# A change to a kernel

A Trainium2 kernel in raw Bass. Each change is traced through the code before it is run; then its result is given, and at the end why.

## The inputs

From the reference program:

~~~python
D_MODEL = 2048
BATCH = 1
SEQ = 256
DEPTH = 1
N_MEM = 256
D_MIX = D_MODEL
GROUP_W = D_MIX // 4
GLA_HEADS = 4
GLA_DV = GROUP_W // GLA_HEADS
GLA_DK = GLA_DV // 2
GLA_QK = GLA_HEADS * GLA_DK
GLA_V = GLA_HEADS * GLA_DV
GLA_RANK = 16
GLA_GATE_NORM = 16.0
GLA_CHUNK = 64
FNET_GROUPS = 4
FNET_CH = GROUP_W // FNET_GROUPS
HY_W = GROUP_W
HY_ORDER = 2
HY_BANDS = 16
HY_EMB = 2 * HY_BANDS + 1
HY_FFN = 64
HY_DECAY_SLOW = -math.log(1e-2) / 1.5
HY_DECAY_FAST = -math.log(1e-2) / 0.3
SC_W = GROUP_W
SHORT_W = 3
IN_SPLITS = (GLA_QK, GLA_QK, GLA_V, GLA_V, 2 * GLA_RANK, GROUP_W, 3 * HY_W, 3 * SC_W)
D_IN = 2 * GLA_QK + 2 * GLA_V + 2 * GLA_RANK + GROUP_W + 3 * HY_W + 3 * SC_W
XA_HEADS = 4
XA_HD = D_MODEL // XA_HEADS
D_FF = ((8 * D_MODEL // 3 + 255) // 256) * 256
EPS = 1e-6
DEPTH_2 = 2
CHUNK = 64
Q_BLOCK = 128
N_A = DEPTH_2 // 2
N_B = DEPTH_2 - N_A
CONV_E = D_MODEL
CONV_WIDTH = 31
DIFF_HEADS = 8
DIFF_HEAD_DIM = 128
DIFF_V = DIFF_HEADS * 2 * DIFF_HEAD_DIM
def setup_inputs(seed=0):
    out = dict(first_inputs(seed))
    for name, value in second_inputs(seed + 1).items():
        if name != "x":
            out[name + "_2"] = value
    return out
def setup_inputs(seed=0):
    import zlib
    import numpy as np
    out = dict(_drawn_inputs(seed))
    spreads = {}
    factors = {'gla_gk_b': 4.565,
     'gla_norm_g': 8.0,
     'hy_ffn_b1': 8.0,
     'hy_ffn_b2': 7.66,
     'hy_sin_freq': 8.0,
     'grp_norm_g': 3.203,
     'mem_norm_g': 8.0,
     'a_norm_g_2': 4.831,
     'a_dw_b_2': 2.892,
     'a_ln_g_2': 6.014,
     'a_ln_b_2': 6.394,
     'kv_norm_g_2': 5.857,
     'k_norm_g_2': 8.0,
     'b_norm_g_2': 6.071,
     'b_q_norm_g_2': 8.0,
     'b_subln_g_2': 8.0}
    for name, (base, spread) in spreads.items():
        noise = np.random.default_rng([zlib.crc32(name.encode()), seed]).standard_normal(out[name].shape)
        drawn = base * np.exp(spread * noise) if base else spread * noise
        out[name] = __import__('jax').numpy.asarray(drawn.astype(out[name].dtype))
    for name, factor in factors.items():
        out[name] = (out[name] * factor).astype(out[name].dtype)
    return out
~~~

## The kernel

This version passes the check below. Parts that the changes do not touch are left out, as marked.

~~~python
import math
import numpy as np
import concourse.bass as bass
from concourse import mybir
F32 = mybir.dt.float32
F32R = mybir.dt.float32r
U32 = mybir.dt.uint32
AF = mybir.ActivationFunctionType
AL = mybir.AluOpType
AX = mybir.AxisListType
P = 128
T = 256
# ... lines 13 to 23 left out
GAINS = [
# ... lines 25 to 27 left out
    ("grp", "grp_norm_g", 12, 1, 33), ("kn", "k_norm_g_2", 1, 1, 45), ("qn", "b_q_norm_g_2", 1, 1, 46),
# ... lines 29 to 32 left out
class Signals:
# ... lines 34 to 36 left out
        if kind not in self.sems:
            self.sems[kind] = self.nc.alloc_semaphore(kind)
        return self.sems[kind]
    def done(self, kind, *key, by=1):
        self.count[kind] = self.count.get(kind, 0) + by
        if self.counting:
            assert not key or (kind,) + key not in self.at, (kind, key)
            self.at[(kind,) + key] = self.count[kind]
        return self.sem(kind), by
    def landed(self, kind, *key):
        return self.done(kind, *key, by=16)
    def of(self, kind, *key):
        return self.sem(kind), 1 if self.counting else self.at[(kind,) + key]
# ... lines 50 to 61 left out
    def wait_ge(self, sem, value):
        if self.seen.get(sem.name, 0) < value:
            self.seen[sem.name] = value
            self.e.wait_ge(sem, value)
# ... lines 66 to 71 left out
    def tensor_copy(self, o, i):
        return self.e.tensor_copy(o, i)
    def tensor_tensor(self, o, a, b, op):
        return self.e.tensor_tensor(o, a, b, op)
# ... lines 76 to 95 left out
class Ring:
    def __init__(self, signals, banks):
        self.signals, self.banks, self.held, self.at = signals, banks, [], {}
    def take(self, key, freed_by):
        n = len(self.held)
        self.held.append(freed_by)
        self.at[key] = n % len(self.banks)
        free = self.held[n - len(self.banks)] if n >= len(self.banks) else None
        return self.ap(key), self.signals.of(*free) if free else (self.signals.sem("w_used"), 0)
    def ap(self, key):
        return self.banks[self.at.get(key, 0)]
# ... lines 107 to 114 left out
def build_program(nc, I, C, out):
    S = Signals(nc)
    done, landed, of, now = S.done, S.landed, S.of, S.now
# ... lines 118 to 146 left out
    FH, ODD = at("FH", AR + 54.5, [2, 2, 128]), at("ODD", AR + 40, [2, 512])
    W3 = at("W3", AR + 26, [2048])
    DEC = at("DEC", AR + 58, [1024])
    WIN = [at("WIN0", AR + 62, [1024]), at("WIN1", AR + 2, [1024])]
    EHI, ELO = at("EHI", AR + 44, [2, T], F32R), at("ELO", AR + 46, [2, T], F32R)
    HF, ED = at("HF", AR + 66, [2, 1024]), at("ED", AR + 74, [2, 1024])
# ... lines 153 to 164 left out
    QE, KD = [at(f"QE{d}", AR + 20 + d * 10, [512]) for d in range(2)], [at(f"KD{d}", AR + 22 + d * 10, [512]) for d in range(2)]
    KN = [at(f"KN{d}", AR + 24 + d * 10, [512]) for d in range(2)]
# ... lines 167 to 190 left out
    SWAP = {"xk": (at("TK", AR + 72, [1024]), None), "xq": (at("TQ", AR + 12, [1024]), at("BQ", AR + 8, [1024])),
             "dk": (at("TDK", AR + 64, [1024]), at("BDK", AR + 68, [1024])),
# ... lines 193 to 200 left out
    SWAPS += [("dk", i) for i in range(4)] + [("dq", 0)]
# ... lines 202 to 216 left out
    pa, pb = Ring(S, banks[4:6]), Ring(S, banks[6:8])
# ... lines 218 to 244 left out
    def plan(name, by, W, c0, w=512, r0=0, kt=16, order=None):
        number[name] = len(chunks)
        W = I[W]
        W = W[0] if len(W.shape) == 3 else W
        chunks.append((by, W, c0, w, r0, kt, order or list(range(0, kt, 4 if w == 512 else 16))))
    for name, by, c0, w in (("g", "act", 1024, 512), ("scb", "act", 3616, 512), ("hy0", "act", 2080, 512),
                            ("hy1", "act", 2592, 512), ("hy2", "act", 3104, 512), ("scc", "act", 4128, 512),
# ... lines 252 to 273 left out
    for i in range(4):
        plan(("co", i), "act", "a_w_out_2", i * 512)
    for i in range(4):
        plan(("dk", i), "dve", "w_kv_2", i * 512)
# ... lines 278 to 285 left out
    TOGETHER = {("mo", 0): ("mo", 1), ("co", 0): ("co", 1)}
    pieces, halves, line, ends = [], [], [], {}
    def plan_pieces(names):
        for m in range(len(chunks[number[names[0]]][6])):
            for name in names:
# ... lines 291 to 293 left out
                src = W[r0 + k * P:r0 + (k + per) * P, c0:c0 + w].rearrange("(k p) c -> p k c", p=P)
# ... lines 295 to 298 left out
                pieces.append((src, per, w))
# ... lines 300 to 304 left out
    POOL_LO = (ends["ca", 0] + 4, ends["co", 1])
# ... lines 306 to 325 left out
        return of("evict_" + by, number[name])
    def evict(name):
        by = chunks[number[name]][0]
        return done("evict_" + by, number[name])
    def mixslice(i):
        return MIX[:, :, i * 512:(i + 1) * 512]
    def nat(buf):
        return lambda t, k: buf[:, t, k * P:(k + 1) * P]
    def heads(ap, c=128):
        return ap.rearrange("p (h c) -> p h c", c=c)
    def ch(ap):
        return ap.rearrange("p (n c) -> p n c", c=64)
    def in_turn(a, b):
        return [(n, j) for j0 in range(0, 8, 2) for n in (a, b) for j in (j0, j0 + 1)]
    behind = {}
    def put(name, j, *steps):
        behind.setdefault((name, j), []).extend(steps)
    def put_each(name, j, steps):
        for n, step in enumerate(steps):
            if step:
                put(name, j + n, step)
    def ahead(h):
        return min(h + min(3, h // 2), len(halves) - 1)
    put("g", -1, ("x1T", 0))
    put_each("g", 0, [("x1T", k) for k in range(2, 16, 2)])
    put("g", 7, ("sine", 1))
    put("scb", 0, ("sarg", 1), ("decay", 0))
    put("scb", 1, ("sin", 1))
    put("scb", 2, ("sine", 2))
    put("scb", 3, ("sarg", 2), ("x1sq", 0))
    put("scb", 4, ("sin", 2), ("window", 0, 0))
    put("scb", 5, ("window", 0, 1), ("x1sq", 1), ("filter", 0, 0))
    put("scb", 6, ("hf", 0, 0), ("filter", 0, 1))
    put("scb", 7, ("hf", 0, 1), ("g_out",), ("decay", 1))
    put("hy0", 0, ("ED", 0, 0), ("ED", 0, 1), ("window", 1, 0))
# ... lines 361 to 376 stand in the diff
    put("sch", 2, ("fold", 1, 0))
    put("sch", 4, ("fold", 1, 1))
    put("sch", 7, ("back", 1, 0))
    put_each("qk", 0, [("back", 1, 1), ("norm", 2), ("rdiag",), ("rows",)])
    put("qk", 2, ("normed", 2))
    put_each("qk", 6, [("norm", 3), ("normed", 3)])
    put("lr", 0, ("qkT", 0), ("qkT", 1))
    gla_slots = [("v", j) for j in range(8)] + [("fnet", j) for j in range(8)] + in_turn(("mo", 0), ("mo", 1))
    for n, *steps in ((0, ("gates", 0)), (1, ("gln", 0)), (2, ("gmin", 0)), (3, ("gcum", 0)), (4, ("dargs", 0), ("gates", 1)),
# ... lines 386 to 392 stand in the diff
                      (19, ("fnet_copy", 2), ("fnet_copy", 3), ("fnet2", 2), ("fnet2", 3)),
                      (20, ("fnet3",), ("norm", 1)), (21, ("glao",)),
                      (22, ("normed", 1), ("gla_sq", 0), ("gla_sq", 1), ("mixT", 4)),
                      (23, ("gla_sum", 0), ("gla_sum", 1), ("mixT", 6)),
                      (24, ("gla_scale", 0)), (25, ("gla_scale", 1)), (26, ("mixT", 0)), (27, ("mixT", 2)), (28, ("mem",))):
        put(*gla_slots[n], *steps)
    put(("mo", 0), -1, ("mixT", 10))
    put(("mo", 2), 1, ("memsq",))
    put_each(("mo", 2), 2, [("memT", k) for k in range(0, 12, 2)])
    put_each(("mo", 3), 0, [("memT", 12), ("memT", 14)])
    put(("mo", 3), 2, ("lambda",))
    put(("mo", 3), 6, ("spread",))
    for i in range(4):
        put(("xkv", i), -1, ("swap", "x2", i))
        put_each(("xkv", i), 4, [("x2T", 4 * i), ("x2T", 4 * i + 2)])
    for i in range(4):
        put(("xkv", i + 1), 3, ("swap", "xk", i))
    for h in range(3):
        n, m = ("xq", h + 1), ("xq", h + 2) if h < 2 else ("xo", 0)
        put(n, -1, ("swap", "xq", h))
        put(n, 4, ("qxT", h))
        put(n, 5, ("att", h))
        put(n, 7, ("attT", h))
        put_each(m, 1, [("atto", h, 0), ("atto", h, 1)])
    put(("xo", 0), 0, ("qxT", 3))
    put_each(("xo", 0), 1, [("att", 3), ("attT", 3)])
    put_each(("xo", 0), 3, [("atto", 3, 0), ("atto", 3, 1)])
    for i in range(4):
        n = ("xo", i + 1) if i < 3 else ("gate", 0)
        put(n, -1, ("swap", "x3", i))
        put_each(n, 4, [("x3T", 4 * i), ("x3T", 4 * i + 2)])
    for i in range(11):
        n = ("down", 0, 0) if i == 5 else ("down", 6, 0) if i == 10 else ("gate", i + 1)
        put(n, -1, ("swap", "ff", i))
        put(n, 5, ("ffT", i))
    for i in range(4):
        n = ("down", 6, i + 1) if i < 3 else ("cb", 0)
        put(n, -1, ("swap", "x4", i))
        put_each(n, 4, [("x4T", 4 * i), ("x4T", 4 * i + 2)])
    put_each(("cb", 0), 2, [("x4scale", 0), ("x4scale", 1), ("x4sq", 0), ("x4sq", 1), ("x4r",)])
    conv_slots = [(n, i) for i in range(4) for n in ("cb", "ca")] + [("cz", i) for i in range(4)]
    conv_slots = [(n, j) for n in conv_slots for j in range(8)]
    START, PACE = 18, 9.1
    def conv_put(slot, *steps):
        put(*conv_slots[int(slot)], *steps)
    def pair_end(q):
        return START + 0.5 + PACE * (q + 1)
    for i in range(4):
        conv_put(16 * i + 18, ("yT", i))
    conv_put(START, ("tap0", 0), ("tap0", 1))
    for q in range(8):
        for piece in range(8):
            conv_put(START + 0.5 + PACE * (q + piece / 8), ("taps", q, piece))
        conv_put(pair_end(q), ("centre", q) if q > 1 else ("copy", q))
        if q < 6:
            conv_put(max(pair_end(q) + 1, 16 * ((q + 2) // 2) + 18), ("tap0", q + 2))
    conv_put(pair_end(1) + 1, ("provisional",))
    conv_put(pair_end(1) + 2, ("centre", 0), ("centre", 1))
    conv_put(pair_end(1) + 4, ("square", 0), ("square", 1), ("add", 1))
    for q in range(2, 7):
        conv_put(pair_end(q) + 1, ("square", q))
        conv_put(pair_end(q) + 2, ("add", q))
    for i in range(3):
        conv_put(8 * i + 73, ("zT", i))
    conv_put(88, ("stats_part",))
    conv_put(91, ("square", 7), ("stats",))
    conv_put(92, ("spread_rstd",), ("statsT",))
    out_slots = conv_slots + in_turn(("co", 0), ("co", 1))
    def out_put(slot, *steps):
        put(*out_slots[slot], *steps)
    out_put(93, ("normal", 0), ("silu_y", 0))
    out_put(94, ("normal", 1), ("gate_z", 0), ("y_hi", 0), ("y_lo", 0))
    out_put(95, ("silu_y", 1), ("gate_z", 1), ("y_hi", 1), ("y_lo", 1))
    out_put(97, ("zT", 3))
    out_put(96, ("normal", 2))
    for q in range(2, 8):
# ... lines 469 to 475 stand in the diff
    put_each(("dk", 0), 6, [("x5bT", 12), ("x5bT", 14)])
    put(("dk", 2), 0, ("mask",))
    for i in range(4):
        n = ("dk", i + 1) if i < 3 else ("dv", 0)
        put(n, -1, ("swap", "dk", i))
        put(n, 4, ("dkT", i))
    diff_slots = [(("dq", i), j) for i in range(4) for j in range(8)] + [(("dz", i), j) for i in range(4) for j in range(8)]
    diff_slots += [(("do", 0), j) for j in range(8)]
    def diff_put(slot, *steps):
        put(*diff_slots[slot], *steps)
    for i in range(4):
        diff_put((11, 20, 26, 35)[i], ("dqT", i))
    put(("dq", 1), -1, ("swap", "dq", 0))
    for n in range(16):
        s = 12 + 3 * n
        for lag, what in ((7, "dscale"), (6, "dsquare"), (5, "do"), (4, "dcopy"), (3, "dt"), (2, "dp"), (1, "dexp"), (0, "ds")):
            if what != "ds":
                diff_put(s + lag, (what, n))
        diff_put(s, ("ds", n))
    for h in range(8):
        s = (44, 47, 50, 53, 59, 62, 66, 68)[h]
        diff_put(s - 1, ("gated", h))
        diff_put(s, ("oT", h))
    def move(e, stage, i, blocks):
        turned, home = SWAP[stage][0], blocks_home(stage, i)
        e.wait_ge(*of("swapped", stage, i))
        if i and stage in ("x2", "x3", "x4", "x5"):
            e.wait_ge(*of("T_lo", "x5b" if stage == "x5" else stage, 4 * i - 2))
        for b in blocks:
            for q in range(4):
                to = home[32 * q:32 * q + 32, :].rearrange("p (t b n) -> p b t n", t=2, b=4)[:, b]
                e.dma_start(to, turned[32 * b:32 * b + 32, q * T:(q + 1) * T].rearrange("p (t n) -> p t n", t=2)) \
# ... lines 508 to 520 stand in the diff
            for q in range(2):
                turn((stage, k0 + 2 * q), (event, k0 + 2 * q), lambda t, j: buf[:, t, (2 * q + j) * P:(2 * q + j + 1) * P])
        def filters(o, t):
# ... lines 524 to 534 stand in the diff
            for part, ring, kind in ((0, pa, "pa"), (1, pb, "pb")):
                for t in range(2):
                    b, free = ring.take(("spectrum", o, part, t), ("spectrum", o, part))
                    e.wait_ge(*free)
                    i = e.matmul(b[:, :], FH[:, t, part, :], ED[:, t, part * 512:(part + 1) * 512], True, True)
                i.then_inc(*done(kind, ("spectrum", o, part)))
        def fold(o, a):
            ring, kind = (pa, "pa") if a == 0 else (pb, "pb")
            e.wait_ge(*(of("short", 0, 2) if o == 0 else of("back", 0, 1)))
            for j in (a, 2 + a):
                b, free = ring.take(("fold", o, j), ("fold", o, a))
                e.wait_ge(*free)
                for t in range(2):
                    i = e.matmul(b[:, :], FD[:, t, j * 128:(j + 1) * 128], mixslice(2)[:, t, :], t == 0, t == 1)
                i.then_inc(*done(kind, ("fold", o, j)))
        def back(o, t):
            b, free = pb.take(("back", o, t), ("back", o, t))
            e.wait_ge(*free)
            for a in range(2):
                e.wait_ge(*of("product", o, a))
            e.wait_ge(*of("d_t", 2))
            for j in range(4):
                i = e.matmul(b[:, :], IDF[:, j, t * P:(t + 1) * P], Y[:, j, :], j == 0, j == 3)
            i.then_inc(*done("pb", ("back", o, t)))
        def gates(d):
            b, free = pa.take(("gates", d), ("gate_min", d))
            e.wait_ge(*free)
            e.wait_ge(*of("d_gk", 2))
            e.wait_ge(*evicted("lr"))
            for p_ in range(2):
                i = e.matmul(b[:, p_ * T:(p_ + 1) * T], GKW[0:32, d, p_ * P:(p_ + 1) * P], LRT[0:32, :], True, True)
            i.then_inc(*done("pa", ("gates", d)))
        def scores(d):
            e.wait_ge(*of("decayed", d, "ks"))
            for par in range(2):
                b, free = pa.take(("scores", d, par), ("score", d, par))
                e.wait_ge(*free)
                r = slice(par * 64, par * 64 + 64)
                for h in (par, 2 + par):
                    for c in range(4):
                        o = slice((c % 2) * 64, (c % 2) * 64 + 64)
                        src = slice((h // 2) * T + c * 64, (h // 2) * T + c * 64 + 64)
                        n = ((h // 2) * 2 + c // 2) * 64
                        i = e.matmul(b[o, n:n + 64], KS[d][r, src], QS[d][r, src], True, True)
                i.then_inc(*done("pa", ("scores", d, par)))
        def states(d):
            order = (0, 1, 2) if d == 0 else (3, 2, 1)
            e.wait_ge(*of("kn", d))
            e.wait_ge(*evicted("v"))
            for par in range(2):
                b, free = pb.take(("states", d, par), ("state", d))
                e.wait_ge(*free)
                for h in range(4):
                    for n, c in enumerate(order):
                        if c % 2 == par:
                            r, o = slice(par * 64, par * 64 + 64), slice((h % 2) * 64, (h % 2) * 64 + 64)
                            m = (h // 2) * T + (n // 2) * P
                            i = e.matmul(b[o, m:m + P], KN[d][r, (c // 2) * T + h * 64:(c // 2) * T + (h + 1) * 64],
                                         VV[r, c // 2, h * 128:(h + 1) * 128], True, True)
                i.then_inc(*done("pb", ("states", d, par)))
        def gla_out():
# ... lines 596 to 598 left out
            for s in range(2):
                b, free = pb.take(("glao", s), ("gla_scaled", s))
                e.wait_ge(*free)
                for h in range(4):
                    for c in (2 * s, 2 * s + 1):
                        half = slice((c % 2) * 64, (c % 2) * 64 + 64)
                        hp = slice((h % 2) * 64, (h % 2) * 64 + 64)
                        o = b[half, h * 128:(h + 1) * 128]
                        n = (h % 2) * T + ((h // 2) * 2 + c // 2) * 64
                        src = slice((h // 2) * T + c * 64, (h // 2) * T + c * 64 + 64)
                        groups[s][c % 2].append((c % 2, o, SCORE[half, n:n + 64], VV[half, c // 2, h * 128:(h + 1) * 128]))
                        if c > 0:
                            groups[s][h % 2].append((c % 2, o, QE[0][hp, src], STATE[0][hp, h // 2, c - 1, :]))
                        if c < 3:
                            groups[s][h % 2].append((c % 2, o, QE[1][hp, src], STATE[1][hp, h // 2, 2 - c, :]))
# ... lines 614 to 625 left out
        def fnet1(g):
            b, free = pa.take(("fnet1", g), ("fnet1", g))
# ... lines 628 to 632 left out
        def fnet2(g):
            buf = MIX[:, g % 2, 512:1024]
            if g == 0:
                for s in range(2):
                    fb, free = pb.take(("fy", s), ("fnet", s))
# ... lines 638 to 644 left out
        def attend(h):
            b, free = pa.take(("att", h), ("att_exp", h))
# ... lines 647 to 655 left out
        def attend_out(h, q):
            k = 4 * h + 2 * q
            b, free = pb.take(("atto", k), ("T_lo", "xo", k))
# ... lines 659 to 666 left out
        def sums(b, groups):
            for n, srcs in enumerate(groups):
                for t in range(2):
                    for k, src in enumerate(srcs):
                        i = e.matmul(b[:, 2 * n + t:2 * n + t + 1], src[:, t * P:(t + 1) * P], ONE[:, 0:1], k == 0, k == 1)
            return i
        def stats_part():
            b, free = pa.take(("stats_part",), ("stats_part", 0))
# ... lines 675 to 677 left out
        def stats():
            b, free = pa.take(("stats",), ("variance", 2))
# ... lines 680 to 683 left out
        def stats_spread():
            b, free = pb.take(("statsT",), ("normalised", 7))
# ... lines 686 to 691 left out
            pb.take(("y",), ("T_lo", "y", 10))
        def diff_scores(n):
            h, t = n // 2, n % 2
            nk = P * (t + 1)
            b, free = pa.take(("ds", n), ("diff_exp", n))
# ... lines 697 to 706 left out
        def diff_turn(n):
            t = n % 2
            b, free = pa.take(("dt", n), ("diff_T", n))
# ... lines 710 to 714 left out
        def diff_out(n):
            h, t = n // 2, n % 2
            b, free = pb.take(("do", n), ("diff_o", n))
# ... lines 718 to 723 left out
        def step(what, *a):
            k = a[0] if a else None
            if what == "sine":
                b, free = pa.take(("sine", k), ("sine", k))
                e.wait_ge(*free)
                if k == 1:
                    e.wait_ge(*of("d_f", 2))
                    i = e.matmul(b[0:64, 0:T], W1[0:33, :], FT[0:33, :], True, True)
                else:
                    e.wait_ge(*of("sine", 1))
                    i = e.matmul(b[0:64, 0:T], W2[0:64, :], S1[0:64, :], True, True)
                i.then_inc(*done("pa", ("sine", k)))
            elif what == "spread":
                b, free = pa.take(("spread",), ("lambda", "all"))
                e.wait_ge(*free)
                e.wait_ge(*of("lambda", "one"))
                e.wait_ge(*of("ones", 0))
                e.matmul(b[:, 0:1], ONE[0:1, :], lam[0:1, 3:4], True, True).then_inc(*done("pa", ("spread",)))
            elif what == "filter":
                filters(*a)
            elif what == "spectrum":
                spectrum(k)
            elif what == "fold":
                fold(*a)
            elif what == "back":
                back(*a)
            elif what == "qkT":
                e.wait_ge(*of("d_id", 0))
                e.wait_ge(*evicted("qk"))
                turn(("qkT", k), ("qkT", k), lambda s, p_: QK[:, s, (2 * k + p_) * P:(2 * k + p_ + 1) * P])
            elif what == "rows":
                b, free = pa.take(("rows",), ("rows", 0))
                e.wait_ge(*free)
                e.wait_ge(*of("rows_diag", 0))
                for t in range(2):
                    i = e.matmul(b[:, t * P:(t + 1) * P], ONE[:, :], RDIAG[:, t, :], True, True)
                i.then_inc(*done("pa", ("rows",)))
            elif what == "gates":
# ... lines 762 to 768 stand in the diff
                states(k)
            elif what == "glao":
                gla_out()
            elif what == "fnet1":
                fnet1(k)
            elif what == "fnet2":
                fnet2(k)
            elif what == "mixT":
                e.wait_ge(*(of("gla_o", 1) if k < 4 else of("normed", k // 4)))
                turn_nat("mix", k, MIX)
            elif what == "qxT" and k == 3:
                e.wait_ge(*evicted(("xq", k)))
                turn_pair("qxT", 4 * k, "qxT", NT)
            elif what == "att":
                attend(k)
            elif what == "attT":
                e.wait_ge(*of("att_p", k))
                turn(("attT", k), ("att_T", k), lambda t, mt: EX[:, t * T + mt * P:t * T + (mt + 1) * P])
            elif what == "atto":
                attend_out(*a)
            elif what == "yT":
                e.wait_ge(*evicted(("ca", k)))
                turn_pair("yT", 4 * k, "yT", TB)
            elif what == "zT":
                e.wait_ge(*evicted(("cz", k)))
                turn_pair("zT", 4 * k, "zT", TB)
            elif what == "tap0":
                pb.take(("taps", k), ("copied", k) if k < 2 else ("centred", k))
            elif what == "provisional":
                b, free = pa.take(("provisional",), ("provisional", 0))
                e.wait_ge(*free)
                e.wait_ge(*of("copied", 1))
                for n in range(4):
                    i = e.matmul(b[:, 0:T], ONE[:, :], CV[:, n, :], n == 0, n == 3)
                i.then_inc(*done("pa", ("provisional",)))
# ... lines 804 to 834 left out
        def operand(name):
# ... lines 836 to 850 left out
            if kind == "co":
                return (Chi, Clo), "y"
            if kind in ("dk", "dv"):
# ... lines 854 to 909 left out
    def act_program(engine):
        e = Engine(engine)
        def t_hi(stage, k, ring, kind, key):
            b, n = flat(LAID[stage][:, k:k + 2, :]) if stage in LAID else ring.ap(key), split_slot(stage, k)
            hi = EHI if (stage, k) == ("mix", 8) else SPLIT[stage][0]
            e.wait_ge(*(of(f"d_{stage}T{k // 4}", 0) if stage in LAID else of(kind, key)))
# ... lines 916 to 947 left out
        def evict_chunk(name):
# ... lines 949 to 955 left out
            elif kind in ("hy0", "hy1", "hy2", "scc"):
                n = ("hy0", "hy1", "hy2", "scc").index(kind)
                e.wait_ge(*(of("short", n - 1, 2) if n else of("window", 1, 1)))
# ... lines 959 to 997 left out
            elif kind == "co":
                evict_squares(name, "x5", i)
            elif kind == "dk":
                evict_head_squares(name, i, of("swapped", "dk", i - 1) if i else full(("co", 3)))
            elif kind == "dv":
                evict_copy(name, lambda h: DV[:, h, i * 512:(i + 1) * 512], scale=rd)
            elif kind == "dq":
                evict_head_squares(name, i, of("pa", ("dqT", 4 * i - 2)) if i > 1 else of("swapped", *(("dq", 0) if i else ("dk", 3))))
# ... lines 1006 to 1008 left out
        def gate_logs(d):
            b = pa.ap(("gates", d))
            e.wait_ge(*of("pa", ("gates", d)))
            if d:
                e.wait_ge(*of("decay_exp", 0, "dk"))
            for p_ in range(2):
                s = slice(p_ * T, (p_ + 1) * T)
                i = e.activation(BB[:, s], b[:, s], AF.Abs, bias=gain("gkb", 2 * d + p_))
# ... lines 1017 to 1022 left out
        def decay_exps(d):
# ... lines 1024 to 1030 left out
            e.activation(KD[d][:, :], KD[d][:, :], AF.Exp, scale=1 / 16).then_inc(*done("decay_exp", d, "kd"))
            e.activation(QE[d][:, :], BB[:, :], AF.Exp, scale=1 / 16).then_inc(*done("decay_exp", d, "qe"))
            e.activation(DK[:, d, :, :], BB[:, :].rearrange("p (a n c) -> p a n c", a=2, c=64)[:, :, :, end], AF.Exp, scale=1 / 16) \
                .then_inc(*done("decay_exp", d, "dk"))
# ... lines 1035 to 1057 left out
        def step(what, *a):
# ... lines 1059 to 1082 left out
            elif what == "window":
# ... lines 1084 to 1086 left out
                if k:
                    e.wait_ge(*of("filter", 0, t, 1))
                elif t:
                    e.wait_ge(*of("T_lo", "x1", 14))
                e.activation(WIN[t][:, :], DEC[:, :], AF.Exp, scale=ALT[:, t, 64:65]).then_inc(*done("window", k, t))
            elif what == "odd":
                if k:
                    e.wait_ge(*of("spectrum", 0, 1))
                for part, ring, kind in ((0, pa, "pa"), (1, pb, "pb")):
                    e.wait_ge(*of(kind, ("spectrum", k, part)))
                    e.activation(ODD[:, part, :], ring.ap(("spectrum", k, part, 1))[:, :]).then_inc(*done("odd", k, part))
            elif what == "norm":
# ... lines 1099 to 1101 left out
                elif k == 3:
                    e.wait_ge(*of("short", 3, 3))
# ... lines 1104 to 1129 left out
            elif what == "mixT":
# ... lines 1131 to 1240 left out
        e.wait_ge(*of("half", 0))
# ... lines 1242 to 1257 left out
    def dve_program(engine):
        e = Engine(engine)
        def t_lo(stage, k, ring, key):
            b, n = flat(LAID[stage][:, k:k + 2, :]) if stage in LAID else ring.ap(key), split_slot(stage, k)
# ... lines 1262 to 1280 left out
        def swap(stage, i):
# ... lines 1282 to 1285 left out
            home_free = {("xq", 0): full(("xkv", 7)), ("dk", 0): full(("co", 3)), ("dq", 0): full(("dv", 3)),
# ... lines 1287 to 1289 left out
            made = {"ff": "up", "xk": "xkv", "xq": "xq", "dk": "dk", "dq": "dq"}
            e.wait_ge(*(evicted((made[stage], i)) if stage in made else of("x_add", stage, i, 1)))
            for t in range(2):
                a = {"ff": AC, "xk": NT, "xq": NT, "dk": ND, "dq": ND}[stage][:, t, :] if stage in made else X[:, t, i * 512:(i + 1) * 512]
# ... lines 1294 to 1314 left out
        def clear_edges(i):
            e.wait_ge(*(of("short", i - 1, 2) if i else of("ED", 1, 1)))
            e.memset(UP[0:1, 0, :], 0.0)
            e.memset(UN[:, 1, :], 0.0).then_inc(*done("edge", i))
        def evict_chunk(name):
# ... lines 1320 to 1322 left out
            if kind in ("hy0", "hy1", "hy2"):
# ... lines 1324 to 1365 left out
                e.wait_ge(*evicted(("cb", i)))
                e.wait_ge(*full(name))
                e.stt(TB[:, 0, :], ps[0], ra[:, 0:1], TB[:, 0, :], AL.mult, AL.mult)
                e.stt(TB[:, 1, :], ps[1], ra[:, 1:2], TB[:, 1, :], AL.mult, AL.mult).then_inc(*evict(name))
            elif kind == "co":
                e.wait_ge(*of("x4_scaled", 1))
                add_x(name, "x5", i)
            elif kind in ("dk", "dq"):
                head_norm(name)
            elif kind == "dv" and i == 3:
                e.wait_ge(*of("d_g1", 0))
                e.tensor_scalar(sg, GC[:, 1, 47:49], 1.0 - LAM_INIT, AL.mult).then_inc(*done("sg", 0))
            elif kind == "do":
                c = slice(i * 512, (i + 1) * 512)
                e.wait_ge(*of("x_add", "x5", 3, 1))
                e.wait_ge(*full(name))
                e.tensor_tensor(X[:, 0, c], ps[0], X[:, 0, c], AL.add).then_inc(*done("fin", i))
                e.tensor_tensor(X[:, 1, c], ps[1], X[:, 1, c], AL.add).then_inc(*evict(name))
        def sine(k):
            b, o, s = pa.ap(("sine", k))[0:64, 0:T], (S1, S2)[k - 1][0:64, :], S3[0:64, :]
            e.wait_ge(*of("d_g1", 0))
            e.wait_ge(*of("pa", ("sine", k)))
            e.tensor_scalar(o, b, (HB1, HB2)[k - 1], AL.add, HFQ, AL.mult).then_inc(*done("sine_step"))
            e.wait_ge(*now("sine_step"))
            e.tensor_scalar(s, o, 1.0 / (2 * math.pi), AL.mult, MAGIC, AL.add).then_inc(*done("sine_step"))
            e.wait_ge(*now("sine_step"))
            e.tensor_scalar(s, s, -MAGIC, AL.add).then_inc(*done("sine_step"))
            for c in (C1, C2, C3):
                e.wait_ge(*now("sine_step"))
                e.stt(o, s, -c, o, AL.mult, AL.add).then_inc(*done("sine_step"))
            e.wait_ge(*now("sine_step"))
            e.tensor_scalar(o, o, 3.1415925, AL.min, -3.1415925, AL.max).then_inc(*done("sine_arg", k))
        def filters(o, t):
            if o:
                e.wait_ge(*of("ED", 0, 1))
# ... lines 1401 to 1408 stand in the diff
                e.memset(HF[0:1, 0, 512:1024], 0.0).then_inc(*done("HF_edge", o))
        def filter_sums(o, t):
            if o:
                e.wait_ge(*of("pb", ("spectrum", 0, 1)))
            e.wait_ge(*of("filter", o, t, 1))
            e.wait_ge(*of("HF_edge", o))
            e.tensor_tensor(ED[:, t, 0:512], HF[:, t, 0:512], HF[:, t, 512:1024], AL.add).then_inc(*done("ED_step"))
            if t == 0:
                e.wait_ge(*now("ED_step"))
                e.wait_ge(*of("d_sk", o))
                e.tensor_tensor(ED[0:1, 0, 0:512], ED[0:1, 0, 0:512], TMP[0:1, 0:512], AL.add)
            e.tensor_tensor(ED[:, t, 512:1024], HF[:, t, 0:512], HF[:, t, 512:1024], AL.subtract).then_inc(*done("ED", o, t))
        def combine(o):
            for part, ring, kind in ((0, pa, "pa"), (1, pb, "pb")):
                even, odd = ring.ap(("spectrum", o, part, 0))[:, :], ODD[:, part, :]
                e.wait_ge(*of("odd", o, part))
                e.tensor_tensor(HS[:, o, 2 * part, :], even, odd, AL.add)
                a, b = (even, odd) if part == 0 else (odd, even)
                e.tensor_tensor(HS[:, o, 2 * part + 1, :], a, b, AL.subtract).then_inc(*done("spectrum", o, part))
        def short(i, s):
            dst = (mixslice(2), HX[:, 0, :, :], HX[:, 1, :, :], mixslice(1))[i]
            def wb(j):
                return CWB[:, j, :].unsqueeze(1).to_broadcast([P, 2, 512])
            if s == 0:
                e.wait_ge(*evicted(("hy0", "hy1", "hy2", "sch")[i]))
                e.wait_ge(*of("d_cw", i))
                e.tensor_tensor(dst, U[:, :, :], wb(1), AL.mult)
                e.wait_ge(*of("edge", i))
                e.wait_ge(*of("d_u", i, 4))
                e.tensor_tensor(UP[:, :, :], UP[:, :, :], wb(0), AL.mult).then_inc(*done("short", i, 0))
            elif s == 1:
                e.tensor_tensor(UN[:, :, :], UN[:, :, :], wb(2), AL.mult)
                e.wait_ge(*of("short", i, 0))
                e.tensor_tensor(dst, dst, UP[:, :, :], AL.add).then_inc(*done("short", i, 1))
            else:
                e.wait_ge(*of("short", i, 1))
                e.tensor_tensor(dst, dst, UN[:, :, :], AL.add).then_inc(*done("short", i, 2))
                if i == 3:
                    e.wait_ge(*of("short", 3, 2))
                    e.wait_ge(*evicted("scb"))
                    e.tensor_tensor(mixslice(3), mixslice(1), mixslice(3), AL.mult).then_inc(*done("short", 3, 3))
        def fold(o, a):
            ring, kind = (pa, "pa") if a == 0 else (pb, "pb")
            br, bi = ring.ap(("fold", o, a)), ring.ap(("fold", o, 2 + a))
            re, im = HS[:, o, a, :], HS[:, o, 2 + a, :]
            yr, yi = Y[:, a, :], Y[:, 2 + a, :]
            e.wait_ge(*of("spectrum", 1, 1))
            if o or a:
                e.wait_ge(*of("product", o if a else 0, 0 if a else 1))
            else:
                e.wait_ge(*of("ED", 1, 1))
# ... lines 1460 to 1468 left out
        def back(o, t):
            e.wait_ge(*of("short", 1 + o, 2))
            e.wait_ge(*of("pb", ("back", o, t)))
            e.tensor_tensor(mixslice(2)[:, t, :], pb.ap(("back", o, t))[:, :], HX[:, o, t, :], AL.mult).then_inc(*done("back", o, t))
        def gate_minima(d):
# ... lines 1474 to 1477 left out
            for p_ in range(2):
                s = slice(p_ * T, (p_ + 1) * T)
                i = e.tensor_scalar(LG[:, s], b[:, s], gain("gkb", 2 * d + p_), AL.add, 0.0, AL.min)
# ... lines 1481 to 1496 left out
        def decay_args(d):
# ... lines 1498 to 1503 left out
            e.tensor_tensor(ch(KD[d][:, :]), spread(end), B, AL.subtract).then_inc(*done("decay_arg", d, "kd"))
        def decayed(d, part):
            for what, o, i in ((("qs", QS, 0), ("ks", KS, 1)), (("kd", KD, 1), ("qe", QE, 0)))[part]:
# ... lines 1507 to 1516 left out
        def states(d):
            order = (0, 1, 2) if d == 0 else (3, 2, 1)
            for par in range(2):
                e.wait_ge(*of("pb", ("states", d, par)))
            e.wait_ge(*of("decay_exp", d, "dk"))
            for p_ in range(2):
                for i, c in enumerate(order):
                    u = pb.ap(("states", d, c % 2))[:, p_ * T + (i // 2) * P:p_ * T + (i // 2 + 1) * P]
                    kind = ("state", d) if p_ and i == 2 else ("state_step",)
                    if i == 0:
                        e.tensor_copy(STATE[d][:, p_, 0, :], u).then_inc(*done(*kind))
                    else:
                        e.wait_ge(*now("state_step"))
                        e.stt(STATE[d][:, p_, i, :], STATE[d][:, p_, i - 1, :], DK[:, d, p_, c:c + 1], u, AL.mult, AL.add) \
# ... lines 1531 to 1598 left out
        def step(what, *a):
# ... lines 1600 to 1613 left out
                e.wait_ge(*of("lambda", "difference"))
                e.tensor_scalar(lam[0:1, 3:4], lam[0:1, 2:3], LAM_INIT, AL.add).then_inc(*done("lambda", "one"))
            elif what == "spread":
                e.wait_ge(*of("pa", ("spread",)))
                e.tensor_scalar(LAM[:, 0:1], pa.ap(("spread",))[:, 0:1], -1.0, AL.mult).then_inc(*done("lambda", "all"))
            elif what == "hf":
                filters(*a)
            elif what == "ED":
                filter_sums(*a)
            elif what == "combine":
                combine(k)
            elif what == "short":
                short(*a)
            elif what == "fold":
                fold(*a)
            elif what == "back":
                back(*a)
            elif what == "normed":
                r, o = cols(("r", ("group", k)), 2), mixslice(k)
                e.wait_ge(*of("rstd", ("group", k)))
                e.tensor_scalar(o[:, 0, :], o[:, 0, :], r[:, 0:1], AL.mult)
                e.tensor_scalar(o[:, 1, :], o[:, 1, :], r[:, 1:2], AL.mult).then_inc(*done("normed", k))
            elif what == "rdiag":
                r = cols(("r", "x1"), 2)
                e.wait_ge(*of("pb", ("back", 1, 1)))
                e.wait_ge(*of("rstd", "x1"))
                e.wait_ge(*of("d_id", 0))
                e.tensor_scalar(RDIAG[:, 0, :], IDN[:, :], r[:, 0:1], AL.mult)
                e.tensor_scalar(RDIAG[:, 1, :], IDN[:, :], r[:, 1:2], AL.mult).then_inc(*done("rows_diag", 0))
            elif what == "gmin":
                gate_minima(k)
            elif what == "gcum":
                gate_sums(k)
            elif what == "dargs":
                decay_args(k)
# ... lines 1649 to 1656 stand in the diff
                states(k)
            elif what == "gla_sum":
                gla_sum(k)
            elif what == "gla_scale":
                gla_scale(k)
            elif what == "fnet_copy":
                e.wait_ge(*(of("normed", 3) if k < 2 else of("pb", ("fy", k - 2))))
                e.wait_ge(*of("pa", ("fnet1", k)))
                e.tensor_copy(MIX[:, k % 2, 512:1024], pa.ap(("fnet1", k))[:, :]).then_inc(*done("fnet1", k))
            elif what == "mixT":
                e.wait_ge(*of("d_g1", 0))
                t_lo("mix", k, pa, ("mix", k))
            elif what == "memT":
                t_lo("mem", k, pa, ("mem", k))
            elif what == "x2T":
                moved_lo("x2", k)
            elif what == "qxT":
                if k < 3:
                    for landed_blocks in landing("xq", k):
                        e.wait_ge(*landed_blocks)
                for q in (4 * k, 4 * k + 2):
                    if k < 3:
                        e.tensor_copy(by_block(QX[:, q, :]), moved("xq", q))
                        e.tensor_copy(by_block(QX[:, q + 1, :]), moved("xq", q + 1)).then_inc(*done("qxT", q))
                    else:
                        e.wait_ge(*of("pa", ("qxT", q)))
                        e.tensor_copy(QX[:, q:q + 2, :], kc(pa.ap(("qxT", q))[:, :])).then_inc(*done("qxT", q))
            elif what == "att":
                b, mx, sm = pa.ap(("att", k)), cols(("att_max", k), 2), cols(("att_sum", k), 2)
                e.wait_ge(*of("pa", ("att", k)))
                e.reduce(mx, kc(b[:, :]), AL.max).then_inc(*done("att_step"))
                e.wait_ge(*now("att_step"))
                e.tensor_scalar(mx, mx, -XSC, AL.mult).then_inc(*done("att_max", k))
                e.wait_ge(*of("att_exp", k))
                e.reciprocal(sm, sm).then_inc(*done("att_step"))
# ... lines 1692 to 1736 left out
            elif what in ("dkT", "dqT"):
                dst, g, scale = (DKT, "kn", 1.0) if what == "dkT" else (DQT, "qn", 128 ** -0.5)
                e.wait_ge(*full(("co", 3) if what == "dkT" else ("dv", 3)))
# ... lines 1740 to 1786 left out
    def pool_program(engine):
        e = Engine(engine)
        def rstd(name, ss, n, width, r):
            e.wait_ge(*of("half", 0))
# ... lines 1791 to 1793 left out
        def load_taps(i, src, c0):
            e.wait_ge(*(of("short", i - 1, 2) if i else of("pb", ("spectrum", 1, 1))))
            e.dma_start(CWB[:, :, :], src[0, :, c0:c0 + 512].partition_broadcast(P)).then_inc(*landed("d_cw", i))
# ... lines 1797 to 1807 left out
        def evict_chunk(name):
            kind, i = (name, 0) if isinstance(name, str) else (name[0], name[-1])
            if kind in ("hy0", "hy1", "hy2"):
# ... lines 1811 to 1831 left out
            elif kind == "co" and i == 3:
                add_rstd("x5")
            elif kind in ("dk", "dq"):
                if name == ("dk", 0):
                    e.wait_ge(*full(("co", 3)))
# ... lines 1837 to 1850 left out
        def step(what, *a):
# ... lines 1852 to 1860 left out
            elif what == "ED" and a == (0, 0):
                e.wait_ge(*of("ED", 0, 0))
                e.dma_start(TMP[0:1, 0:512], I["hy_skip"][0, 1:2, :]).then_inc(*landed("d_sk", 1))
            elif what == "tables":
                e.wait_ge(*of("spectrum", 1, 1))
# ... lines 1866 to 1909 left out
        e.memset(HALF, -0.5).then_inc(*done("half", 0))
# ... lines 1911 to 1939 left out
    def sp_program(engine):
        e = Engine(engine)
        def load_piece(n):
            src, per, w = pieces[n]
            e.dma_start(kc(RAW[:, n % 4, 0:per * w], w), src).then_inc(*landed(f"d_w{n % 4}", n))
# ... lines 1945 to 1948 left out
        src, per, w = pieces[0]
        e.dma_start(kc(RAW[:, 0, 0:1024], w), src[:, 0:2, :]).then_inc(*landed("d_w_first", 0))
        e.dma_start(kc(RAW[:, 0, 1024:2048], w), src[:, 2:4, :]).then_inc(*landed("d_w0", 0))
# ... lines 1952 to 2029 left out
LAID_OUT = {src for _, src, _, _, _ in GAINS} - {"final_norm_g"} | {src for src, _ in HYV} | {"a_dw_w_2"}
def laid_out(inputs):
# ... lines 2032 to 2034 left out
    for _, src, n, g, r in GAINS:
        gains[g, r:r + n] = inputs[src].reshape(n, 128)
    for src, r in HYV:
        gains[1, r, 0:64] = inputs[src].reshape(64)
# ... lines 2039 to 2062 left out
~~~

## The check

Each version is built for the chip and then run in the instruction-level simulator with its race detector on. The run must end, and the outputs must be finite and agree with the reference within bounds. A version can fail by a data race, a semaphore race, a deadlock, NaN or inf, wrong values, a read of memory that it has not written, or a refusal by the build. The simulator fills memory that was never written with NaN and refuses most reads of bytes that still belong to an earlier tile.

## Change 1, to the kernel above

~~~diff
--- before.py
+++ after.py
@@ -361,16 +361,16 @@
     put("hy0", 1, ("window", 1, 1))
     put("hy0", 2, ("spectrum", 0))
     put("hy0", 3, ("odd", 0))
-    put("hy0", 4, ("combine", 0), ("filter", 1, 0))
-    put("hy0", 5, ("hf", 1, 0), ("filter", 1, 1))
-    put("hy0", 6, ("hf", 1, 1))
-    put("hy0", 7, ("ED", 1, 0), ("ED", 1, 1))
-    put("hy1", 0, ("spectrum", 1))
-    put("hy1", 1, ("odd", 1))
-    put("hy1", 2, ("combine", 1))
-    put("hy1", 3, ("tables",))
+    put("hy0", 4, ("combine", 0))
+    put("hy0", 5, ("filter", 1, 0), ("filter", 1, 1))
+    put("hy0", 6, ("hf", 1, 0), ("hf", 1, 1))
+    put("hy1", 0, ("ED", 1, 0), ("ED", 1, 1))
+    put("hy1", 1, ("spectrum", 1))
+    put("hy1", 2, ("odd", 1))
+    put("hy1", 3, ("combine", 1))
+    put("hy1", 4, ("tables",))
     for n, i in (("hy1", 0), ("hy2", 1), ("scc", 2), ("qk", 3)):
-        put_each(n, 3, [("short", i, s) for s in range(3)])
+        put_each(n, 3 if i else 4, [("short", i, s) for s in range(3)])
     put("scc", 0, ("fold", 0, 0))
     put("scc", 2, ("fold", 0, 1))
     put_each("scc", 6, [("back", 0, 0), ("back", 0, 1)])
@@ -386,7 +386,7 @@
                       (5, ("dexpo", 0)), (6, ("dmul", 0, 0), ("gln", 1)), (7, ("dmul", 0, 1), ("gmin", 1)),
                       (8, ("gcum", 1)), (9, ("scores", 0), ("dargs", 1)), (10, ("masked", 0), ("dexpo", 1)),
                       (11, ("kn", 0), ("dmul", 1, 0)), (12, ("keys", 0), ("dmul", 1, 1)), (13, ("states", 0), ("scores", 1)),
-                      (14, ("masked", 1), ("decayed_states", 0), ("mixT", 8)), (15, ("kn", 1)), (16, ("keys", 1), ("states", 1)),
+                      (14, ("masked", 1), ("decayed_states", 0), ("mixT", 8)), (15, ("kn", 1), ("keys", 1)), (16, ("states", 1)),
                       (16, ("fnet1", 0), ("fnet1", 1)),
                       (17, ("decayed_states", 1), ("fnet_copy", 0), ("fnet_copy", 1), ("mixT", 12)),
                       (18, ("fnet2", 0), ("fnet2", 1), ("mixT", 14), ("fnet1", 2), ("fnet1", 3)),
@@ -469,7 +469,7 @@
         out_put(92 + 2 * q, ("silu_y", q))
         out_put(93 + 2 * q, ("gate_z", q), *([("normal", q + 1)] if q < 7 else []), ("y_hi", q), ("y_lo", q))
     for i, n, j, *slots in ((0, ("co", 1), 6, (("co", 2), 3), (("co", 2), 4)), (1, ("co", 2), 4, (("co", 3), 1), (("co", 3), 2)),
-                            (2, ("co", 3), 2, (("co", 3), 7), (("dk", 0), 0)), (3, ("dk", 0), 0, (("dk", 0), 4), (("dk", 0), 5))):
+                            (2, ("co", 3), 2, (("co", 3), 7), (("dk", 0), 0)), (3, ("dk", 0), -1, (("dk", 0), 4), (("dk", 0), 5))):
         put(n, j, ("swap", "x5", i))
         for k, slot in zip((4 * i, 4 * i + 2), slots):
             put(*slot, ("x5T", k), *([("x5bT", k)] if i < 3 else []))
@@ -508,13 +508,13 @@
                     .then_inc(*landed(f"d_move{b}", stage, i, q))
     def pe_program(engine):
         e = Engine(engine)
-        def turn(key, freed_by, src):
-            b, free = pa.take(key, freed_by)
+        def turn(key, freed_by, src, ring=pa, kind="pa"):
+            b, free = ring.take(key, freed_by)
             e.wait_ge(*free)
             for j in range(2):
                 for t in range(2):
                     i = e.transpose(b[:, j * T + t * P:j * T + (t + 1) * P], src(t, j), IDN[:, :])
-            i.then_inc(*done("pa", key))
+            i.then_inc(*done(kind, key))
         def turn_nat(stage, k, buf):
             turn((stage, k), ("T_lo", stage, k), lambda t, j: buf[:, t, (k + j) * P:(k + j + 1) * P])
         def turn_pair(stage, k0, event, buf):
@@ -524,11 +524,11 @@
             e.wait_ge(*of("sine", 2))
             e.wait_ge(*of("d_hw3", 0))
             for half in range(2):
-                b, free = pa.take(("filter", o, t, half), ("filter", o, t, half))
+                b, free = (pb if t else pa).take(("filter", o, t, half), ("filter", o, t, half))
                 e.wait_ge(*free)
                 c = o * 1024 + half * 512
                 e.matmul(b[:, :], S2[0:64, t * P:(t + 1) * P], W3[0:64, c:c + 512], True, True) \
-                    .then_inc(*done("pa", ("filter", o, t, half)))
+                    .then_inc(*done("pb" if t else "pa", ("filter", o, t, half)))
         def spectrum(o):
             e.wait_ge(*of("ED", o, 1))
             e.wait_ge(*of("d_fd", 2))
@@ -762,7 +762,7 @@
                 gates(k)
             elif what == "kn":
                 e.wait_ge(*of("decayed", k, "kd"))
-                turn(("kn", k), ("kn", k), lambda p_, s: KD[k][:, p_ * T + s * P:p_ * T + (s + 1) * P])
+                turn(("kn", k), ("kn", k), lambda p_, s: KD[k][:, p_ * T + s * P:p_ * T + (s + 1) * P], pb, "pb")
             elif what == "scores":
                 scores(k)
             elif what == "states":
@@ -1401,8 +1401,8 @@
             e.wait_ge(*of("window", o, t))
             for half in range(2):
                 c = slice(half * 512, (half + 1) * 512)
-                e.wait_ge(*of("pa", ("filter", o, t, half)))
-                e.tensor_tensor(HF[:, t, c], pa.ap(("filter", o, t, half))[:, :], WIN[t][:, c], AL.mult) \
+                e.wait_ge(*of("pb" if t else "pa", ("filter", o, t, half)))
+                e.tensor_tensor(HF[:, t, c], (pb if t else pa).ap(("filter", o, t, half))[:, :], WIN[t][:, c], AL.mult) \
                     .then_inc(*done("filter", o, t, half))
             if t == 0:
                 e.wait_ge(*of("filter", o, 0, 1))
@@ -1649,8 +1649,8 @@
             elif what == "dmul":
                 decayed(*a)
             elif what == "keys":
-                e.wait_ge(*of("pa", ("kn", k)))
-                e.tensor_copy(KN[k][:, :], pa.ap(("kn", k))[:, :]).then_inc(*done("kn", k))
+                e.wait_ge(*of("pb", ("kn", k)))
+                e.tensor_copy(KN[k][:, :], pb.ap(("kn", k))[:, :]).then_inc(*done("kn", k))
             elif what == "masked":
                 scores(k)
             elif what == "decayed_states":
~~~

### Trace

1. The hunks, in order.
   - Schedule, hy0/hy1: `filter 1 *` goes to slot hy0 5 and `hf 1 *` to hy0 6. `ED 1 *` goes from hy0 7 to hy1 0, spectrum/odd/combine/tables move one slot later, and `short 0 *` starts at hy1 4.
   - GLA slots: `keys 1` goes from slot 16 to slot 15.
   - x5: the swap of i=3 goes from (dk 0, 0) to (dk 0, -1).
   - `turn` gains a ring and a semaphore kind.
   - PE `filters`: t=1 uses pb (banks 6:8) and semaphore "pb".
   - PE `kn`: uses pb and "pb".
   - DVE `filters` and DVE `keys`: read and wait to match.

2. Filter banks. Is a bank overwritten before DVE has read it? No earlier pb take appears in the printed schedule up to scb 6, so filter(0,1,0) and (0,1,1) take entries 0 and 1. Spectrum(0) part 1 takes entries 2 and 3, and `held[n - len(self.banks)]` makes them wait for filter(0,1,0) and filter(0,1,1), which are DVE's multiplies. Filter(1,1,*) takes entries 4 and 5 and waits for ("spectrum",0,1), incremented by combine(0) at hy0 4, before hy0 5. Spectrum(1) part 1 takes 6 and 7 and waits for filter(1,1,*), from hy0 6. On pa the pairs interleave in the same way. DVE looks up the same key in the same ring, and `"pb" if t else "pa"` matches on both sides. Closed.

3. The new "pb" increments. Can a wait be met by the wrong one? Every printed pb increment comes from a TensorE instruction in program order. The Trainium skill's tensor engine page states that matmuls start and complete in program order, so a count identifies its instruction. Closed by `.then_inc(*done("pb" if t else "pa", ...))`.

4. kn on pb. The takes run back(1,0), back(1,1), kn0, states0 par 0, states0 par 1, kn1, states1 par 0, states1 par 1. kn0 waits for DVE's back(1,0), and states0 par 0 waits for back(1,1). states0 par 1 waits for ("kn",0), copied by `keys 0` at slot 12, before slot 13. kn1 at slot 15 waits for ("state",0), incremented by decayed_states 0 at slot 14. states1 par 0 waits for ("state",0) and par 1 for ("kn",1), now copied at slot 15. Both KN buffers are separate. No cycle; the transpose still writes [128, 512] fp32, one 2 KiB bank. Closed.

5. Buffers of the second filter. Does `hf 1` overwrite HF early? Its o=1 branch waits for `of("ED", 0, 1)`, and that step stands at hy0 0. ED(1) overwrites ED after `of("pb", ("spectrum", 0, 1))`, which TensorE's order places after spectrum(0)'s part-0 reads. WIN for k=1 waits for filter(0,t,1). Closed.

6. Who waits for ED(1,1)? The readers printed are PE spectrum(1) (`of("ED", o, 1)`), now at hy1 1 after hy1 0; DVE fold(0,0) at scc; and `clear_edges`: `e.wait_ge(*(of("short", i - 1, 2) if i else of("ED", 1, 1)))`. `clear_edges` is a DVE function, and ED(1,1) is incremented by DVE itself in `filter_sums`. DVE is one in-order queue, so the wait for i=0 must be issued after the `ED 1 1` step. Where is `clear_edges(0)` issued?

7. The call itself is left out. It is defined directly above DVE's `evict_chunk`, whose first branch is `if kind in ("hy0", "hy1", "hy2"):`. ACT evicts those chunks (plan lists them with "act"), so DVE's part there is something other than the eviction. The waits fit: clear_edges(1) needs short(0,2), put at hy1 5 before and at hy1 6 now; clear_edges(2) needs short(1,2) at hy2 5; clear_edges(0) needed ED(1,1) at hy0 7. Each was the last matching step inside its own chunk.

8. Can DVE's eviction hook for hy0 come later than slot hy1 0? The driver loop is left out, but the dk chunks constrain it. `put(n, -1, ("swap", "dk", i))` with n = ("dk", i+1) makes DVE wait for `evicted(("dk", i))`, and dk is planned "dve", evicted by DVE's `head_norm(name)` inside `evict_chunk`. On one queue that eviction must be issued before hook -1 of the next chunk, or the passing version would stop. Read the same way for hy0, whose successor in the plan is hy1, `evict_chunk("hy0")` comes before hook (hy1, -1), hence before (hy1, 0).

9. DVE order after the change is then hy0 6 `hf 1`, evict_chunk("hy0") with clear_edges(0) waiting for ED(1,1), and hy1 0 `ED 1 0`, `ED 1 1`. The value awaited is incremented only by a later instruction on the same queue. DVE stops; spectrum(1) on PE waits for ED(1,1), Pool's `load_taps(0)` waits for pb spectrum(1,1), and short(0) never issues. In the old order `ED 1 1` sat at hy0 7, in front of the eviction. This is followed to a hang, with the unseen call as its only assumption.

10. Other moved readers. `tables` at hy1 4 waits for spectrum(1,1), now at hy1 3. short(0,0) at hy1 4 waits for d_cw 0, loaded after PE's spectrum(1) at hy1 1. ACT's eviction of hy1 waits for short(0,2), at hy1 6 on DVE, inside the chunk. These close on their own.

11. The x5 swap. In the old list, i=2 puts x5T 10 and x5bT 10 into (dk 0, 0) first, and i=3 then appends its swap behind them. `move` waits for `of("T_lo", "x5b", 4 * i - 2)`, that is 10, before refilling the home buffer. Now swap 3 stands in hook -1, ahead of x5bT 10. Is that a cycle? DVE's swap first needs x_add x5 3, from the eviction of co 3, which precedes hook -1 by step 8. The queue that issues `move` is left out: on SP the wait simply lasts until slot 0, while on ACT it would precede ACT's own step for x5bT 10 and block it. Data stays ordered either way through the T_lo wait. This one remains possible, and would also be a hang.

12. Ranking. The ring changes hold. The DVE self-wait at the end of hy0 is met first and does not depend on timing; the x5 move would come much later. No printed access loses its ordering, so races and wrong values are less likely than a stop. The forecast is a deadlock: DVE waits in `clear_edges(0)` for ED(1,1), which its own queue issues only in slot hy1 0.

Verdict before the run: it deadlocks (chance of passing: 27 in 100).

### Result

The version deadlocked.

~~~text
DeadlockException: Deadlock detected!
simulate(): machine quiescent with 11 timeline(s) still parked — deadlock:
  Core 0: DVE waits for an instruction of its own.
  Core 0: DVE is stuck at I-5262 (Memset, kernel.py:93): ED (Sem112) is 2 and must be >= 4. DVE I-5271 (TensorTensor, kernel.py:75) would add 1, but comes 6 instructions after this wait, on the same engine; 1 more instruction would add to it.
  Core 0: ACT is stuck at I-2346 (Activation, kernel.py:71): pa (Sem107) is 7 and must be >= 8. PE I-9346 (Matmult, kernel.py:67) would add 1, but comes 2 instructions after I-9343, where PE is stuck; 101 more instructions would add to it.
  Core 0: PL is stuck at I-1383 (DMACopy, kernel.py:95): pb (Sem110) is 5 and must be >= 6. PE I-9350 (Matmult, kernel.py:67) would add 1, but comes 4 instructions after I-9343, where PE is stuck; 44 more instructions would add to it.
  Core 0: PE is stuck at I-9343 (EventSemaphore, just before kernel.py:67): ED (Sem112) is 2 and must be >= 4. DVE I-5271 (TensorTensor, kernel.py:75) would add 1, but comes 6 instruction
~~~

## Trying a fix

Step 9 found it: DVE's memset I-5262 needs ED at 4, while I-5271, the first ED(1) increment, follows on its own queue. PE's I-9343 awaits the same 4. Likely from step 11, x5 swap 3 repeats the slip: its move awaits x5bT 10, placed later.

~~~diff
--- before.py
+++ after.py
@@ -365,5 +365,5 @@
     put("hy0", 5, ("filter", 1, 0), ("filter", 1, 1))
     put("hy0", 6, ("hf", 1, 0), ("hf", 1, 1))
-    put("hy1", 0, ("ED", 1, 0), ("ED", 1, 1))
+    put("hy0", 7, ("ED", 1, 0), ("ED", 1, 1))
     put("hy1", 1, ("spectrum", 1))
     put("hy1", 2, ("odd", 1))
@@ -470,5 +470,5 @@
         out_put(93 + 2 * q, ("gate_z", q), *([("normal", q + 1)] if q < 7 else []), ("y_hi", q), ("y_lo", q))
     for i, n, j, *slots in ((0, ("co", 1), 6, (("co", 2), 3), (("co", 2), 4)), (1, ("co", 2), 4, (("co", 3), 1), (("co", 3), 2)),
-                            (2, ("co", 3), 2, (("co", 3), 7), (("dk", 0), 0)), (3, ("dk", 0), -1, (("dk", 0), 4), (("dk", 0), 5))):
+                            (2, ("co", 3), 2, (("co", 3), 7), (("dk", 0), 0)), (3, ("dk", 0), 0, (("dk", 0), 4), (("dk", 0), 5))):
         put(n, j, ("swap", "x5", i))
         for k, slot in zip((4 * i, 4 * i + 2), slots):
~~~

Both ED(1) steps again precede the memset on DVE, and still follow both hf 1 steps at hy0 6. Spectrum 1 stays at hy1 1, and the two-ring filters and kn on pb stay. Swap 3 again follows x5bT 10 in its slot. The remaining risk is an unseen reader of the moved spectrum or of the kn banks, which the first stop would have hidden. Chance of passing: 83 in 100.

The patched version passed the check.

The run confirms that the ED steps at hy0 7 cure the stop; the patched version was not run on a chip. The x5 hunk adds more order than that stop called for and gives up the earlier swap. It rests on a guess at the left-out issuer of `move`. "Repeats the slip" is unproven: `of("T_lo", "x5b" if stage == "x5" else stage, 4 * i - 2)` can merely last on another queue.

## Why change 1 failed

The deciding rule is one engine executing its queue in order, which the PSUM page of the Trainium skill states for VectorE as strict FIFO. Before the change, `put("hy0", 7, ("ED", 1, 0), ("ED", 1, 1))` put both increments ahead of the wait in `clear_edges`, so the wait only ordered the memsets after them. A chip would hang on the same semaphore wait (not run).

The trace in hindsight. The forecast of a deadlock was right, and steps 6 to 9 decided it. Step 8 inferred the place of the unprinted call from the dk chunks, and the message bears it out. Step 2's "Filter(1,1,*) takes entries 4 and 5" holds, since `spectrum` takes two banks for each part and two pb filter takes precede it; its "No earlier pb take appears in the printed schedule" agrees with the message, in which pb stands at 5 before spectrum(1) part 1: four filter increments and one of spectrum(0).

Step 11 left the x5 swap open because the issuer of `move` is unprinted. The runs do not settle it: the failing version stopped long before that swap, and the patched version puts it back at (dk 0, 0). The ring changes of steps 2 to 4 stand in the patched version, which passed.

To carry over. When a step is moved to a later slot of a software schedule, find every wait whose count needs the moved increment, including those in per-chunk hooks outside the slot list. Check that none on the same engine is now issued before the increment, and that none on another engine closes a cycle back to it. A wait for a lower count of the same semaphore may stand in front.
